# A change to a kernel

A Trainium2 kernel in raw Bass. Each change is traced through the code before it is run; then its result is given, and at the end why.

## The inputs

From the reference program:

~~~python
D_MODEL = 1024
BATCH = 1
SEQ = 512
DEPTH = 1
CHUNK = 64
Q_BLOCK = 128
EPS = 1e-6
NEG_INF = -1e30
N_ATTN_HEADS = 8
HEAD_DIM = D_MODEL // (2 * N_ATTN_HEADS)
V_HEAD_DIM = 2 * HEAD_DIM
QK_WIDTH = N_ATTN_HEADS * 2 * HEAD_DIM
ATTN_WIDTH = N_ATTN_HEADS * V_HEAD_DIM
D_RNN = (5 * D_MODEL) // 4
RNN_BLOCK = 64
N_RNN_BLOCKS = D_RNN // RNN_BLOCK
CONV_WIDTH = 4
RG_C = 8.0
N_BRANCH = 2
IN_SPLITS = (QK_WIDTH, 2 * QK_WIDTH, 2 * QK_WIDTH + ATTN_WIDTH,
             2 * QK_WIDTH + ATTN_WIDTH + D_RNN, 2 * QK_WIDTH + ATTN_WIDTH + 2 * D_RNN)
IN_COLS = 2 * QK_WIDTH + ATTN_WIDTH + 2 * D_RNN + N_BRANCH * D_MODEL
PEER_HEADS = 8
PEER_N_KEYS = 128
PEER_N_EXPERTS = PEER_N_KEYS ** 2
PEER_QDIM = 256
PEER_HALF = PEER_QDIM // 2
PEER_TOPK = 16
PEER_BLOCK = 128
MEM_LEN = 256
HEAD_DIM_2 = 64
ATTN_WIDTH_2 = D_MODEL // 2
N_Q_HEADS = ATTN_WIDTH_2 // HEAD_DIM_2
N_KV_HEADS = N_Q_HEADS // 4
Q_PER_KV = N_Q_HEADS // N_KV_HEADS
WINDOW = 128
BLOCK = 128
def setup_inputs(seed=0):
    out = dict(first_inputs(seed))
    for name, value in second_inputs(seed + 1).items():
        if name != "x":
            out[name + "_2"] = value
    return out
def setup_inputs(seed=0):
    import zlib
    import numpy as np
    out = dict(_drawn_inputs(seed))
    spreads = {}
    factors = {'b_gate': 4.836,
     'q_norm_g': 3.118,
     'k_norm_g': 2.879,
     'lambda_k2': 5.692,
     'subln_g': 2.781,
     'b_rg_a': 8.0,
     'b_rg_x': 8.0,
     'g_ffn1_2': 2.948,
     'g_mix_2': 3.229,
     'g_q_2': 8.0,
     'g_k_2': 8.0,
     'sinks_2': 200.0,
     'b_dw_2': 17.972,
     'g_conv_ln_2': 17.658,
     'b_conv_ln_2': 44.163,
     'g_mem_2': 8.0,
     'g_mq_2': 8.0,
     'g_mk_2': 8.0,
     'g_ffn2_2': 3.291}
    for name, (base, spread) in spreads.items():
        noise = np.random.default_rng([zlib.crc32(name.encode()), seed]).standard_normal(out[name].shape)
        drawn = base * np.exp(spread * noise) if base else spread * noise
        out[name] = jnp.asarray(drawn.astype(out[name].dtype))
    for name, factor in factors.items():
        out[name] = (out[name] * factor).astype(out[name].dtype)
    return out
~~~

## The kernel

This version passes the check below. Parts that the changes do not touch are left out, as marked.

~~~python
from contextlib import ExitStack
import concourse.bass as bass
from concourse import mybir
F32 = mybir.dt.float32
F32R = mybir.dt.float32r
BF16 = mybir.dt.bfloat16
U32 = mybir.dt.uint32
I32 = mybir.dt.int32
ALU = mybir.AluOpType
ACT = mybir.ActivationFunctionType
AX_X = mybir.AxisListType.X
T = 512
D = 1024
EPS = 1e-6
LAM_INIT = 0.2
INV_FREQ = [1.0, 0.1939227432012558, 0.03760603070259094, 0.007292664609849453,
            0.0014142135623842478, 0.00027424818836152554, 5.3182957344688475e-05,
            1.0313385246263351e-05]
PCOLS = {}
def _cols():
    at = 0
    for name, n in (("norm1_g", 8), ("b_gate", 16), ("q_norm_g", 1), ("k_norm_g", 1), ("subln_g", 1),
                    ("conv_w", 40), ("conv_b", 10), ("b_rg_a", 10), ("b_rg_x", 10), ("rg_lambda", 10),
                    ("norm2_g", 8), ("g_ffn1_2", 8), ("g_mix_2", 8), ("g_q_2", 1), ("g_k_2", 1),
                    ("sinks_2", 8), ("w_dw_2", 62), ("b_dw_2", 2), ("g_conv_ln_2", 2),
                    ("b_conv_ln_2", 2), ("g_mem_2", 8), ("g_mq_2", 1), ("g_mk_2", 1), ("g_ffn2_2", 8)):
        PCOLS[name] = at
        at += n
    return at
NP = _cols()
C_ID, C_ONE, C_BLK, C_IOTA, C_PERM, C_MASK2, C_MASK1, C_INVF, C_EPS, C_EPS2, C_HPI, NC_ = (
    0, 128, 256, 384, 512, 640, 896, 960, 961, 962, 963, 964)
FG = [(0, 8), (8, 8), (16, 6)]
def unit_order():
    u = []
    for c in range(0, 12, 2):
        if c < 10:
            u += [("w_in", x + c + i, 1024) for i in range(2) for x in (24, 34)]
        if c:
            u += [("w_rg", c - 2 + i, 256) for i in range(2)]
    for m in range(8):
        u += [("w_in", 52 + m, 1024), ("w_brr", 2 * m, 640), ("w_brr", 2 * m + 1, 640)]
    for h in range(8):
        u += [("w_in", h, 1024), ("w_in", 8 + h, 1024), ("w_in", 16 + h, 1024)]
    for m in range(8):
        u += [("w_in", 44 + m, 1024), ("w_bra", m, 1024)]
    u += [("w_out", m, 1024) for m in range(8)]
    U = [("pu", i, 1024) for i in range(128)]
    for j in range(16):
        u += [("w_pq", j, 1024), U.pop(0), U.pop(0), ("sk", j, 128), U.pop(0)]
        if j % 2:
            u += [U.pop(0) for _ in range(4)]
    u += U
    for g in range(16):
        for half in range(2):
            u += [("pv", (g * 2 + half) * 4 + p, 1024) for p in range(4)]
    for f in ("1", "2"):
        if f == "2":
            u += [("w_mkv", c, 1024) for c in range(4)]
            u += [("w_in2", c, 1024) for c in (4, 5, 6, 8, 7, 9, 0, 1, 2, 3, 10, 11)]
            u += [("w_out2", m, 1024) for m in range(8)]
        for gi in range(4):
            if gi < 3:
                for i in range(FG[gi][0], sum(FG[gi])):
                    u += [("wg" + f, i, 1024), ("wu" + f, i, 1024)]
            if gi > 0:
                u += [("wd" + f, (gi - 1) * 8 + m, FG[gi - 1][1] * 128) for m in range(8)]
    return u
class Queue:
    def __init__(self, sem):
        self.sem, self.items, self.n, self.seen = sem, [], 0, {}
    def wait(self, toks):
        for t in toks:
            if t is None:
                continue
            sem, v = t
            if self.seen.get(id(sem), 0) < v:
                self.seen[id(sem)] = v
                self.items.append((0, sem, v))
    def put(self, f, w=(), inc=True):
        self.wait(w)
        self.items.append((1, f, inc))
        if inc:
            self.n += 1
            return (self.sem, self.n)
        return None
    def emit(self, eng):
        for kind, a, b in self.items:
            if kind == 0:
                eng.wait_ge(a, b)
            elif kind == 2:
                a(eng).then_inc(b, 16)
            elif b:
                a(eng).then_inc(self.sem, 1)
            else:
                a(eng)
class Vec(Queue):
    def tt(self, out, a, b, op, w=()):
        return self.put(lambda e: e.tensor_tensor(out, a, b, op), w)
    def ts(self, out, a, s1, s2, op0, op1=None, w=()):
        if op1 is None:
            return self.put(lambda e: e.tensor_scalar(out, a, s1, None, op0), w)
        return self.put(lambda e: e.tensor_scalar(out, a, s1, s2, op0, op1), w)
    def stt(self, out, a, s, b, op0, op1, w=()):
        return self.put(lambda e: e.scalar_tensor_tensor(out=out, in0=a, scalar=s, in1=b, op0=op0, op1=op1), w)
    def recip(self, out, a, w=()):
        return self.put(lambda e: e.reciprocal(out, a), w)
    def copy(self, out, a, w=()):
        return self.put(lambda e: e.tensor_copy(out, a), w)
    def red(self, out, a, op, w=()):
        return self.put(lambda e: e.tensor_reduce(out, a, AX_X, op), w)
    def max8(self, out, a, w=()):
        return self.put(lambda e: e.max(out, a), w)
    def idx8(self, out, m, a, w=()):
        return self.put(lambda e: e.max_index(out, m, a), w)
    def rep8(self, out, m, a, w=()):
        return self.put(lambda e: e.match_replace(out, m, a, -3.0e38), w)
    def scan(self, out, a, b, w=()):
        return self.put(lambda e: e.tensor_tensor_scan(out, a, b, 0.0, ALU.mult, ALU.add), w)
    def fill(self, out, v, w=()):
        return self.put(lambda e: e.memset(out, v), w)
class Act(Queue):
    logs = False
    def act(self, out, a, func, w=(), scale=1.0, bias=None, acc=None, own=False):
        if func == ACT.Ln or (func == ACT.Exp and not own):
            if not self.logs:
                self.put(lambda e: e.preload_act_table_set("natural_log_exp_and_others"), (), False)
            self.logs = True
        elif func != ACT.Square:
            self.logs = False
        if bias is None:
            if acc is None:
                return self.put(lambda e: e.activation(out, a, func, scale=scale), w)
            return self.put(lambda e: e.activation(out, a, func, scale=scale, accum_out=acc), w)
        if acc is None:
            return self.put(lambda e: e.activation(out, a, func, bias=bias, scale=scale), w)
        return self.put(lambda e: e.activation(out, a, func, bias=bias, scale=scale, accum_out=acc), w)
    def copy(self, out, a, w=()):
        return self.put(lambda e: e.activation(out, a, ACT.Copy), w)
class Ten(Queue):
    def mm(self, out, l, r, start, stop, w=(), inc=False):
        return self.put(lambda e: e.matmul(out, l, r, start=start, stop=stop, skip_group_check=True), w, inc)
    def mm3(self, out, lh, ll, rh, rl, start, stop, w=(), inc=False):
        self.mm(out, lh, rh, start, False, w)
        self.mm(out, lh, rl, False, False)
        return self.mm(out, ll, rh, False, stop, (), inc)
    def tr(self, out, a, ident, w=(), inc=False):
        return self.put(lambda e: e.transpose(out, a, ident), w, inc)
class Sync(Queue):
    def dma(self, out, a, sem, w=()):
        self.wait(w)
        self.items.append((2, lambda e: e.dma_start(out, a), sem[0]))
        sem[1] += 16
        return (sem[0], sem[1])
class Slot:
    def __init__(self, ap, sem=None):
        self.ap, self.free, self.held, self.sem = ap, (), False, sem
    def give(self, *toks):
        assert self.held
        self.held, self.free = False, toks
class Slots:
    def __init__(self, slots):
        self.slots, self.i = slots, 0
    def take(self):
        for _ in range(len(self.slots)):
            s = self.slots[self.i % len(self.slots)]
            self.i += 1
            if not s.held:
                s.held = True
                return s
        raise AssertionError("no free slot")
def f(ap):
    return ap.bitcast(F32)
def build(nc, a, out, stop_after=None, dbg=None):
    with ExitStack() as ctx:
        nsem = [0]
        def sem():
            nsem[0] += 1
            return ctx.enter_context(nc.semaphore(f"s{nsem[0]}"))
        base = 16512
        pos = [base]
        def at(name, cols, dt, offset=None, size=4):
            off = pos[0] if offset is None else offset
            t = nc.alloc_sbuf_tensor_at(name, [128, cols], dt, offset=off)
            if offset is None:
                pos[0] += (cols * size + 31) // 32 * 32
            return t, off
        NRAW, NW = 5, 5
        raw_t, _ = at("raw", NRAW * 1024, F32)
        whl_t, _ = at("whl", NW * 2048, F32R)
        X_t, _ = at("X", 4096, F32)
        H_t, h_off = at("H", 8192, F32R)
        GA_t, _ = at("GA", 8192, F32, offset=h_off)
        S_t, s_off = at("S", 16384, F32R)
        ST_t, _ = at("ST", 16384, F32, offset=s_off)
        scr_t, _ = at("scr", 10 * 512, F32)
        pad_t, _ = at("pad", 2 * 544, F32)
        cst_t, _ = at("cst", NC_, F32)
        prm_t, _ = at("prm", NP, F32)
        cos_t, _ = at("rope", 1024, F32)
        idb_t, _ = at("idb", 128, BF16, size=2)
        m2b_t, _ = at("m2b", 256, BF16, size=2)
        m1b_t, _ = at("m1b", 64, BF16, size=2)
        sm_t, _ = at("sm", 256, F32)
        su_t, _ = at("su", 256, U32)
        assert pos[0] <= nc.sbuf_usable_end
        pb = [ctx.enter_context(nc.psum_tensor(f"pb{i}", [128, 512], F32)) for i in range(8)]
        gd = nc.dram_tensor("gd", [128, 128, 512], F32).ap()
        ad = nc.dram_tensor("ad", [128, 128, 512], F32).ap()
        V, A, P, G, S = Vec(sem()), Act(sem()), Ten(sem()), Vec(sem()), Sync(sem())
        def cst(c, n):
            return cst_t[:, c:c + n]
        def prm(name, i=0, n=1):
            return prm_t[:, PCOLS[name] + i:PCOLS[name] + i + n]
        ident, ones, blk, iota = cst(C_ID, 128), cst(C_ONE, 128), cst(C_BLK, 128), cst(C_IOTA, 128)
        perm, invf, eps, eps2, hpi = cst(C_PERM, 128), cst(C_INVF, 1), cst(C_EPS, 1), cst(C_EPS2, 1), cst(C_HPI, 1)
        X = [X_t[:, 512 * k:512 * k + 512] for k in range(8)]
        Hh = [H_t[:, 512 * k:512 * k + 512] for k in range(8)]
        Hl = [H_t[:, 4096 + 512 * k:4096 + 512 * k + 512] for k in range(8)]
        scr = Slots([Slot(scr_t[:, 512 * i:512 * i + 512], [sem(), 0]) for i in range(10)])
        bank = [Slot(pb[i][:, :]) for i in range(8)]
        units = unit_order()
        wsem = [[sem(), 0] for _ in range(NRAW)]
        raw_free = [() for _ in range(NRAW)]
        part_free = [() for _ in range(NW)]
        st = {"dma": 0, "split": 0, "get": 0}
        landed, parted = {}, {}
        def w_load():
            j = st["dma"]
            if j >= len(units):
                return
            name, i, n = units[j]
            r = j % NRAW
            landed[j] = S.dma(raw_t[:, r * 1024:r * 1024 + n], a[name][i, :, 0:n], wsem[r], w=raw_free[r])
            st["dma"] += 1
# ... lines 236 to 252 left out
        def w_get(name, i, ahead=NW - 1):
            j = st["get"]
            assert units[j][:2] == (name, i), (units[j], name, i)
            while st["split"] < min(j + ahead, len(units)):
                w_split()
            st["get"] += 1
            hi, lo, t = parted.pop(j)
            return hi, lo, t, j
        def w_done(j, tok):
            part_free[j % NW] = (tok,)
        c_sem, p_sem, x_sem = [sem(), 0], [sem(), 0], [[sem(), 0] for _ in range(4)]
        def load_x(w=()):
            return [S.dma(X_t[:, 1024 * i:1024 * i + 1024].rearrange("p (k t) -> p k t", k=2),
                          a["x"][:, 2 * i:2 * i + 2, :], x_sem[i], w=w) for i in range(4)]
        c_in = S.dma(cst_t[:, :], a["cst"], c_sem)
        x_in = load_x()
        p_in = S.dma(prm_t[:, :], a["prm"], p_sem)
        for _ in range(NRAW):
# ... lines 271 to 278 left out
        def sums(chunks, toks, lhs, b, n):
            last = None
            for k, c in enumerate(chunks):
                s = scr.take()
                t = A.act(s.ap[:, 0:n], c, ACT.Square, w=(toks[k],) + tuple(s.free))
                last = P.mm(b.ap[:, 0:n], lhs, s.ap[:, 0:n], k == 0, k == len(chunks) - 1,
                            w=(t,) + (tuple(b.free) if k == 0 else ()), inc=True)
                s.give(last)
            return last
        def rstd(b, n, width, tok, gain=1.0, bias=None):
            r = scr.take()
            t = A.act(r.ap[:, 0:n], b.ap[:, 0:n], ACT.Ln, w=(tok,) + tuple(r.free),
                      scale=gain / width, bias=eps if bias is None else bias)
            b.give(t)
            t = A.act(r.ap[:, 0:n], r.ap[:, 0:n], ACT.Exp, w=(t,), scale=-0.5)
            return r, t
        def norm(chunks, toks, gains, hi, lo, n, free=(), beside=None):
# ... lines 296 to 316 left out
            return res
        def linear(name, i, b, hh, hl, toks, n=T, w=(), start=True, stop=True, kk=8, take=True):
            hi, lo, t, j = w_get(name, i)
            if take:
                assert not b.held
                b.held = True
                w = tuple(w) + tuple(b.free)
            for k in range(kk):
                last = P.mm3(b.ap[:, 0:n], hi[:, 128 * k:128 * k + 128], lo[:, 128 * k:128 * k + 128],
                             hh[k], hl[k], start and k == 0, stop and k == kk - 1,
                             w=((t,) + tuple(w) if k == 0 else ()) + (toks[k],), inc=k == kk - 1)
            w_done(j, last)
            return last
        def linear2(names, bs, hh, hl, toks):
            us = [w_get(n, i, NW - 1 - e) for e, (n, i) in enumerate(names)]
            last = [None, None]
            for k in range(8):
                for e in range(2):
                    hi, lo, t, j = us[e]
                    last[e] = P.mm3(bs[e].ap, hi[:, 128 * k:128 * k + 128], lo[:, 128 * k:128 * k + 128],
                                    hh[k], hl[k], k == 0, k == 7,
                                    w=((t,) + tuple(bs[e].free) if k == 0 else ()) + (toks[k],), inc=k == 7)
            for e in range(2):
                w_done(us[e][3], last[e])
            return last
        def linear_g(name, i, b, hh, hl, toks, n=T, cuts=(4,)):
            hi, lo, t, j = w_get(name, i)
            for k in range(8):
                if k in cuts:
                    yield
                last = P.mm3(b.ap[:, 0:n], hi[:, 128 * k:128 * k + 128], lo[:, 128 * k:128 * k + 128],
                             hh[k], hl[k], k == 0, k == 7,
                             w=((t,) + tuple(b.free) if k == 0 else ()) + (toks[k],), inc=k == 7)
            w_done(j, last)
            return last
        def yield_all(g):
            while True:
                try:
                    next(g)
                except StopIteration as e:
                    return e.value
        def parts(src, hi, lo, w=(), free=()):
            t = A.copy(hi, src, w=tuple(w) + tuple(free))
            return V.tt(lo, src, f(hi), ALU.subtract, w=(t,) + tuple(w))
        x_tok = [x_in[k // 2] for k in range(8)]
        pad = [pad_t[:, 544 * i:544 * i + 544] for i in range(2)]
        pad0 = [V.fill(pad[i][:, 0:32], 0.0) for i in range(2)]
        pad_free = [(), ()]
        h1 = norm(X, x_tok, [prm("norm1_g", k) for k in range(8)], Hh, Hl, T,
                  beside=lambda: [w_split() for _ in range(2)])
# ... lines 367 to 415 left out
        rh = [S_t[:, 512 * c:512 * c + 512] for c in range(10)]
        rl = [S_t[:, 5120 + 512 * c:5120 + 512 * c + 512] for c in range(10)]
# ... lines 418 to 421 left out
        r_tok = [None] * 10
        cv_free = [()] * 4
        staged = {}
        def rnn_in(c):
            i = c % 2
            b, by = bank[i], bank[2 + i]
            if c == 0:
                for z in (b, by):
                    z.held = True
                t, ty = linear2((("w_in", 24), ("w_in", 34)), (b, by), Hh, Hl, h1)
            else:
                t = linear("w_in", 24 + c, b, Hh, Hl, h1)
            t = A.copy(pad[i][:, 32:544], b.ap, w=(t,) + tuple(pad_free[i]) + (pad0[i],))
            b.give(t)
            cv = rhf[c]
            wv = [prm("conv_w", 4 * c + j) for j in range(4)]
            t = V.ts(cv, pad[i][:, 32:544], wv[3], prm("conv_b", c), ALU.mult, ALU.add, w=(t,))
            for j in (2, 1, 0):
                t = V.stt(cv, pad[i][:, 29 + j:541 + j], wv[j], cv, ALU.mult, ALU.add, w=(t,))
            pad_free[i] = (t,)
            pt = parts(cv, cvh[c % 4], cvl[c % 4], w=(t,), free=cv_free[c % 4])
            if c:
                ty = linear("w_in", 34 + c, by, Hh, Hl, h1)
            gt = A.act(rlf[c], by.ap, ACT.Gelu_apprx_tanh, w=(ty,))
            by.give(gt)
            staged[c] = (pt, gt)
        def rnn_out(pair):
            s = {}
            for c in pair:
                pt, gt = staged[c]
                hi, lo, wt, j = w_get("w_rg", c)
                br, bx = bank[4 + 2 * (c % 2)], bank[5 + 2 * (c % 2)]
                br.held = bx.held = True
                ch, cl = cvh[c % 4], cvl[c % 4]
                tr = P.mm3(br.ap, hi[:, 0:128], lo[:, 0:128], ch, cl, True, True,
                           w=(wt, pt) + tuple(br.free), inc=True)
                tx = P.mm3(bx.ap, hi[:, 128:256], lo[:, 128:256], ch, cl, True, True,
                           w=tuple(bx.free), inc=True)
                w_done(j, tx)
                cv_free[c % 4] = (tx,)
                r, g, m = scr.take(), scr.take(), scr.take()
                t = A.act(r.ap, br.ap, ACT.Sigmoid, w=(tr,) + tuple(r.free), bias=prm("b_rg_a", c))
                br.give(t)
                t2 = A.act(g.ap, bx.ap, ACT.Sigmoid, w=(tx,) + tuple(g.free), bias=prm("b_rg_x", c))
                bx.give(t2)
                tm = A.act(m.ap, r.ap, ACT.Tanh, w=(t,) + tuple(m.free), scale=nsp[:, c:c + 1])
                gx = V.tt(g.ap, g.ap, rhf[c], ALU.mult, w=(t2, pt))
                s[c] = [r, g, m, tm, gx]
            for c in pair:
                r, g, m, tm, gx = s[c]
                ta = A.act(r.ap, r.ap, ACT.Exp, w=(tm,), scale=nsp[:, c:c + 1], own=True)
                t = A.act(rhf[c], r.ap, ACT.Square, w=(ta, gx))
                t = V.stt(m.ap, rhf[c], 1.0, m.ap, ALU.add, ALU.mult, w=(t,))
                s[c][3:] = [ta, t]
            for c in pair:
                r, g, m, ta, t = s[c]
                t = A.act(m.ap, m.ap, ACT.Sqrt, w=(t,), scale=-1.0)
                t = V.tt(g.ap, g.ap, m.ap, ALU.mult, w=(t,))
                t = V.scan(rhf[c], r.ap, g.ap, w=(t, ta))
                r.give(t)
                g.give(t)
                m.give(t)
                t = V.tt(rlf[c], rlf[c], rhf[c], ALU.mult, w=(t, staged[c][1]))
                t = A.copy(rh[c], rlf[c], w=(t,))
                s[c] = t
            for c in pair:
                r_tok[c] = V.tt(rl[c], rlf[c], f(rh[c]), ALU.subtract, w=(s[c],))
        for c in range(0, 10, 2):
            rnn_in(c)
            rnn_in(c + 1)
            if c:
                rnn_out((c - 2, c - 1))
        rnn_out((8, 9))
        m_tok = []
        for m in range(8):
            bg, bo = bank[m % 2], bank[2 + m % 2]
            t = linear("w_in", 52 + m, bg, Hh, Hl, h1)
            s = scr.take()
            tg = A.act(s.ap, bg.ap, ACT.Sigmoid, w=(t,) + tuple(s.free), bias=prm("b_gate", 8 + m))
            bg.give(tg)
            linear("w_brr", 2 * m, bo, rh[0:5], rl[0:5], r_tok[0:5], kk=5, stop=False)
            t = linear("w_brr", 2 * m + 1, bo, rh[5:10], rl[5:10], r_tok[5:10], kk=5, start=False, take=False)
            rn_last = t
            t = V.tt(X[m], bo.ap, s.ap, ALU.mult, w=(t, tg, h1[m]))
            bo.give(t)
            s.give(t)
            m_tok.append(t)
        def region(o, n):
            return S_t[:, o:o + n]
        def regionf(o, n):
            return ST_t[:, o:o + n]
        oh = [region(512 * h, 512) for h in range(8)]
        ol = [region(4096 + 512 * h, 512) for h in range(8)]
        ohf = [regionf(512 * h, 512) for h in range(8)]
        olf = [regionf(4096 + 512 * h, 512) for h in range(8)]
        qk = [[region(8192 + 2048 * i + 512 * j, 512) for j in range(4)] for i in range(2)]
        qkf = [[regionf(8192 + 2048 * i + 512 * j, 512) for j in range(4)] for i in range(2)]
        vv = [[region(12288 + 1024 * i + 512 * j, 512) for j in range(2)] for i in range(2)]
        vvf = [[regionf(12288 + 1024 * i + 512 * j, 512) for j in range(2)] for i in range(2)]
        dts = Slots([Slot([region(14336 + 1024 * i + 512 * j, 512) for j in range(2)]) for i in range(2)])
        for s in dts.slots:
            s.free = (rn_last,)
        qk_free = [(rn_last,), (rn_last,)]
        vv_free = [(rn_last,), (rn_last,)]
        pbank = Slots([bank[0], bank[1]])
        sbank = Slots([Slot([bank[2], bank[3]]), Slot([bank[4], bank[5]])])
        for s in sbank.slots:
            s.free = tuple(t for b in s.ap for t in b.free)
# ... lines 530 to 533 left out
        def group_sums(sq, tok, lhs, n=T):
            b = pbank.take()
            t = P.mm(b.ap[:, 0:n], lhs, sq[:, 0:n], True, True, w=(tok,) + tuple(b.free), inc=True)
            return b, t
        def root(b, t, width, gain=1.0, bias=None, n=T):
            return rstd(b, n, width, t, gain, bias)
        def scaled(r, t, gain, xf, n=T):
            t = V.stt(xf[:, 0:n], xf[:, 0:n], gain, r.ap[:, 0:n], ALU.mult, ALU.mult, w=(t,))
            r.give(t)
            return t
        def parts_in_place(hi, lo, lof, t, w=()):
            t = A.copy(hi, lof, w=(t,) + tuple(w))
            return V.tt(lo, lof, f(hi), ALU.subtract, w=(t,))
        def raw_and_squares(b, t, xf, sqf, free, n=T):
            t1 = A.copy(xf[:, 0:n], b.ap[:, 0:n], w=(t,) + tuple(free))
            t2 = A.act(sqf[:, 0:n], b.ap[:, 0:n], ACT.Square)
            b.give(t2)
            return t2
        def rows_of(xf, t, hi, lo, n=4):
            b = pbank.take()
            for k in range(n):
                tt = P.tr(b.ap[:, 128 * k:128 * k + 128], xf[:, 128 * k:128 * k + 128], ident,
                          w=(t,) + (tuple(b.free) if k == 0 else ()), inc=k == n - 1)
            t = parts(b.ap[:, 0:128 * n], hi, lo, w=(tt,))
            b.give(t)
            return t
# ... lines 560 to 563 left out
        def o_norms(b_and_r):
            for h, r, t in b_and_r:
                t = scaled(r, t, prm("subln_g"), olf[h])
                o_tok[h] = parts_in_place(oh[h], ol[h], olf[h], t)
        def o_roots():
            res = []
            while o_wait:
                h, t = o_wait.pop(0)
                b, t = group_sums(ohf[h], t, ones)
                r, t = root(b, t, 128, gain=1.0 / 0.64, bias=eps2)
                res.append((h, r, t))
            return res
        def proj():
            for h in range(8):
                i = h % 2
                q_h, q_l, k_h, k_l = qk[i]
                qf, kf = (qkf[i][1], qkf[i][0]), (qkf[i][3], qkf[i][2])
                b = pbank.take()
                t = yield from linear_g("w_in", h, b, Hh, Hl, h1)
                while past["scores"] < h - 2:
                    yield
                tq = raw_and_squares(b, t, qf[0], qf[1], qk_free[i])
                yield
                b = pbank.take()
                t = yield from linear_g("w_in", 8 + h, b, Hh, Hl, h1)
                tk = raw_and_squares(b, t, kf[0], kf[1], qk_free[i])
                yield
                bv = pbank.take()
                lv = linear_g("w_in", 16 + h, bv, Hh, Hl, h1, cuts=(2, 5))
                next(lv)
                rs = []
                for x, sq in ((tq, qf[1]), (tk, kf[1])):
                    b, t = group_sums(sq, x, blk)
                    rs.append(root(b, t, 64))
                ors = o_roots()
                next(lv)
                t1 = scaled(*rs[0], prm("q_norm_g"), qf[0])
                t2 = scaled(*rs[1], prm("k_norm_g"), kf[0])
                t1 = parts_in_place(q_h, q_l, qf[0], t1)
                t2 = parts_in_place(k_h, k_l, kf[0], t2)
                ready[h] = [t1, t2, None]
                yield
                t = yield from lv
                while past["values"] < h - 2:
                    yield
                t = A.copy(vvf[i][1], bv.ap, w=(t,) + vv_free[i])
                bv.give(t)
                o_norms(ors)
                yield
                ready[h][2] = rows_of(vvf[i][1], t, vv[i][0], vv[i][1])
        class Item:
            pass
        def first_scores(it):
            h, qb = it.h, it.qb
            while h not in ready:
                next(side)
            tq, tk = ready[h][0:2]
            q_h, q_l, k_h, k_l = qk[h % 2]
            n = it.n = 128 * (qb + 1)
            sb = sbank.take()
            for c in range(2):
                b, r = sb.ap[c].ap, slice(64 * c, 64 * c + 64)
                P.mm3(b[:, 0:n], q_h[r, 128 * qb:128 * qb + 128], q_l[r, 128 * qb:128 * qb + 128],
                      k_h[r, 0:n], k_l[r, 0:n], True, False, w=(tq, tk) + tuple(sb.free))
                t = P.mm(b[:, n - 64:n], idb_t[:, :], m1b_t[:, :], False, True, w=(masks,), inc=True)
            if qb == 3:
                qk_free[h % 2] = (t,)
                past["scores"] = h
            soft(it, sb, t, n, None)
# ... lines 633 to 654 left out
        def first_weigh(it):
            rc, sm = it.small.ap[:, 16:18], it.small.ap[:, 8:10]
            n = it.n
            t = V.recip(rc, sm, w=(it.t,))
            t = V.tt(rc[:, 1:2], rc[:, 1:2], neglam, ALU.mult, w=(t,))
            p0, p1 = it.p
            t = V.ts(p1.ap[:, 0:n], p1.ap[:, 0:n], rc[:, 1:2], None, ALU.mult, w=(t,))
            t = V.stt(p0.ap[:, 0:n], p0.ap[:, 0:n], rc[:, 0:1], p1.ap[:, 0:n], ALU.mult, ALU.add, w=(t,))
            p1.give(t)
            it.small.give(t)
            it.t = t
        def first_turn(it):
            n = it.qb + 1
            for k in range(n):
                ks = slice(128 * k, 128 * k + 128)
                t = P.tr(tbank.ap[:, ks], it.p[0].ap[:, ks], ident,
                         w=(it.t,) + (tuple(tbank.free) if k == 0 else ()), inc=k == n - 1)
            it.p[0].give(t)
            d = it.d = dts.take()
            it.t = parts(tbank.ap[:, 0:128 * n], d.ap[0][:, 0:128 * n], d.ap[1][:, 0:128 * n], w=(t,),
                         free=tuple(d.free))
            tbank.free = (it.t,)
        def first_values(it):
# ... lines 678 to 688 left out
            if qb == 3:
                vv_free[i] = (t,)
                past["values"] = h
                t1 = A.copy(olf[h], obank.ap, w=(t, rn_last))
                t1 = A.act(ohf[h], obank.ap, ACT.Square)
                obank.free = (t1,)
                o_wait.append((h, t1))
        def pipeline(items, fns, step):
            scores, weigh, turn, values = fns
            for n in range(len(items) + 2):
                if n >= 2:
                    turn(items[n - 2])
                if 1 <= n <= len(items):
                    weigh(items[n - 1])
                if n < len(items):
                    scores(items[n])
                step()
                if n >= 2:
                    values(items[n - 2])
                step()
        side = proj()
        items = []
        for h in range(8):
            for qb in range(4):
                it = Item()
                it.h, it.qb = h, qb
                items.append(it)
        pipeline(items, (first_scores, first_weigh, first_turn, first_values), lambda: next(side, None))
        for _ in side:
            pass
        o_norms(o_roots())
        for s in sbank.slots:
            for b in s.ap:
                b.free = tuple(s.free)
        mh, ml = ([region(8192 + 512 * m, 512) for m in range(8)],
                              [region(12288 + 512 * m, 512) for m in range(8)])
        g_tok = []
        for m in range(8):
            bg, bo = bank[m % 2], bank[2 + m % 2]
            t = linear("w_in", 44 + m, bg, Hh, Hl, h1)
            s = scr.take()
            tg = A.act(s.ap, bg.ap, ACT.Sigmoid, w=(t,) + tuple(s.free), bias=prm("b_gate", m))
            bg.give(tg)
            t = linear("w_bra", m, bo, oh, ol, o_tok)
            last_bra = t
            t = V.tt(s.ap, bo.ap, s.ap, ALU.mult, w=(t, tg))
            bo.give(t)
            t = V.tt(s.ap, s.ap, X[m], ALU.add, w=(t, m_tok[m]))
            t = parts(s.ap, mh[m], ml[m], w=(t,), free=tuple(vv_free[0]) + tuple(vv_free[1]) + tuple(qk_free[1]))
            s.give(t)
            g_tok.append(t)
        x_back = load_x((g_tok[7],))
        x1 = []
        for m in range(8):
            b = bank[m % 2]
            t = linear("w_out", m, b, mh, ml, g_tok)
            t2 = V.tt(X[m], X[m], b.ap, ALU.add, w=(t, x_back[m // 2]))
            b.give(t2)
            x1.append(t2)
        last_out = t
        def finish(toks):
            tt = S.dma(out.rearrange("(k p) t -> p k t", p=128),
                       X_t[:, :].rearrange("p (k t) -> p k t", k=8), x_sem[0], w=tuple(toks))
            S.wait((tt,))
        def peer():
            h2 = norm(X, x1, [prm("norm2_g", k) for k in range(8)], Hh, Hl, T)
            ST = ST_t[:, :]
            spill = []
            ub = Slots([bank[0], bank[1]])
            G1 = Slots([bank[4], bank[5], bank[2], bank[3]])
            AHEAD, KEEP = 3, 9
# ... lines 760 to 908 left out
                def put_away():
                    q, b, p = full.pop(0)
                    so = stages.slots[q // 16 % 2]
                    g = q % 16
                    t = A.copy(so.ap[:, :, 4 * g:4 * g + 4].rearrange("p i u -> p u i"),
                               b.ap.rearrange("p (u i) -> p u i", u=4), w=(p,) + tuple(so.free))
                    b.give(t)
                    so.free = ()
                    if g == 15:
                        tb = q // 16
                        t = S.dma(gd[:, :, 64 * tb:64 * tb + 64].rearrange("i p t -> p i t"), so.ap, so.sem, w=(t,))
                        so.free = (t,)
# ... lines 921 to 946 left out
            def u_steps(n):
                for _ in range(n):
                    next(uc, None)
# ... lines 950 to 961 left out
            def ga_load(p):
                s = ga[p % 4]
                S.dma(s.ap[0].rearrange("p (i t) -> p i t", i=2),
                      gd[2 * p:2 * p + 2, :, :].rearrange("i p t -> p i t"), s.sem,
                      w=tuple(s.free) + tuple(gdone) + (spill[2 * p], spill[2 * p + 1]))
                t = S.dma(s.ap[1].rearrange("p (i t) -> p i t", i=2),
                          ad[2 * p:2 * p + 2, :, :].rearrange("i p t -> p i t"), s.sem)
                loads.append((s, t))
# ... lines 970 to 981 left out
            def weigh(g):
                w_ = wac[g % 2]
                res = []
                for p in range(4):
                    s, t = loads.pop(0)
                    t = V.tt(s.ap[1], s.ap[0], s.ap[1], ALU.mult, w=(t,))
                    t = parts(s.ap[1], w_.ap[0][:, 1024 * p:1024 * p + 1024],
                              w_.ap[1][:, 1024 * p:1024 * p + 1024], w=(t,), free=tuple(w_.free))
                    s.free = (t,)
                    if 4 * g + p + 4 < 64:
                        ga_load(4 * g + p + 4)
                    res.append(t)
                    yield
                toks[g] = res
# ... lines 996 to 1028 left out
        def u_last(q):
            return (q.sem, q.n)
# ... lines 1031 to 1097 left out
        def mixer(xt):
# ... lines 1099 to 1134 left out
            def turned_by_position(tok, xf, n7):
                t3 = P.mm(n7.ap, perm, xf, True, True, w=(tok,) + tuple(n7.free), inc=True)
                s = scr.take()
                t4 = V.tt(s.ap, n7.ap, cos_t[:, 512:1024], ALU.mult, w=(t3, rope_tok) + tuple(s.free))
                n7.give(t4)
                t2 = V.tt(xf, xf, cos_t[:, 0:512], ALU.mult, w=(t3,))
                t2 = V.tt(xf, xf, s.ap, ALU.add, w=(t2, t4))
                s.give(t2)
                return t2
            cy = []
            for c in range(2):
                b = pbank.take()
                t = yield_all(linear_g("w_in2", 6 + c, b, Hh, Hl, hx))
                b2 = pbank.take()
                if c == 0:
                    kt = scaled(*kr, prm("g_k_2"), klf)
                t2 = yield_all(linear_g("w_in2", 8 + c, b2, Hh, Hl, hx))
                s = scr.take()
                ts_ = A.act(s.ap, b2.ap, ACT.Sigmoid, w=(t2,) + tuple(s.free))
                b2.give(ts_)
                tp = V.tt(pad[c][:, 32:544], s.ap, b.ap, ALU.mult, w=(t, ts_) + tuple(pad_free[c]))
                b.give(tp)
                s.give(tp)
                cy.append(tp)
                if c == 0:
                    kt = turned_by_position(kt, klf, pbank.take())
                    k_tok = parts_in_place(kh, kl, klf, kt)
                    v_tok = rows_of(vlf, tv0, vh, vl)
            def q_proj(i):
                b = pbank.take()
                t = yield from linear_g("w_in2", (0, 1, 2, 3, 10, 11)[i], b, Hh, Hl, hx, cuts=(3, 6))
                qd = qs.take()
                q_h, q_l, qhf, qlf = qd.ap
                t = raw_and_squares(b, t, qlf, qhf, qd.free)
                yield
                b, t = group_sums(qhf, t, blk)
                r, t = root(b, t, 64)
                yield
                t = scaled(r, t, prm("g_q_2") if i < 4 else prm("g_mq_2"), qlf)
                yield
                if i < 4:
                    t = turned_by_position(t, qlf, pbank.take())
                    yield
                queries[i] = (qd, parts_in_place(q_h, q_l, qlf, t))
                yield
            queries = {}
            mk_tok, mv_tok = [None] * 2, [None] * 2
            def mem_keys():
                for c in range(2):
                    b, t = group_sums(mkhf[c], tmk[c], blk, n=256)
                    r, t = root(b, t, 64, n=256)
                    yield
                    t = scaled(r, t, prm("g_mk_2"), mklf[c], n=256)
                    mk_tok[c] = parts_in_place(mkh[c], mkl[c], mklf[c], t)
                    mv_tok[c] = rows_of(mvlf[c], tmk[2 + c], mvh[c], mvl[c], n=2)
                    yield
            def conv():
                toks = []
                for c in range(2):
                    y, t = ylf[4 + c], cy[c]
                    wd = [prm("w_dw_2", 31 * c + j) for j in range(31)]
                    t = V.ts(y, pad[c][:, 32:544], wd[30], prm("b_dw_2", c), ALU.mult, ALU.add,
                             w=(t, mem_done))
                    for j in range(30):
                        t = V.stt(y, pad[c][:, 2 + j:514 + j], wd[j], y, ALU.mult, ALU.add, w=(t,))
                        if j % 2:
                            yield
                    toks.append(t)
                b = pbank.take()
                for c in range(2):
                    p = P.mm(b.ap, ones, ylf[4 + c], c == 0, c == 1, w=(toks[c],) + tuple(b.free), inc=True)
                yield
                for c in range(2):
                    y = ylf[4 + c]
                    t = V.stt(y, b.ap, -1.0 / 256, y, ALU.mult, ALU.add, w=(p,))
                    toks[c] = A.act(yhf[4 + c], y, ACT.Square, w=(t, mem_done))
                b.give(t)
                yield
                b = pbank.take()
                for c in range(2):
                    p = P.mm(b.ap, ones, yhf[4 + c], c == 0, c == 1, w=(toks[c],) + tuple(b.free), inc=True)
                r, rt = root(b, p, 256)
                yield
                for c in range(2):
                    y = ylf[4 + c]
                    t = V.stt(y, y, prm("g_conv_ln_2", c), r.ap, ALU.mult, ALU.mult, w=(rt,))
                    t1 = A.act(y, y, ACT.Silu, w=(t,), bias=prm("b_conv_ln_2", c))
                    y_tok[4 + c] = parts_in_place(yh[4 + c], yl[4 + c], y, t1)
                r.give(t)
            vt = ([vh[:, 128 * k:128 * k + 128] for k in range(4)], [vl[:, 128 * k:128 * k + 128] for k in range(4)])
            def chain(*gens):
                for g in gens:
                    yield from g
            side2 = chain(mem_keys(), *(q_proj(i) for i in range(1, 6)))
            cv = conv()
            for _ in q_proj(0):
                next(cv)
            for s in sbank.slots:
                s.free = tuple(t for b in s.ap for t in b.free)
            def second_scores(it):
                i, qb = it.i, it.qb
                while i not in queries:
                    next(side2)
                qd, q_tok = queries[i]
                it.local = i < 4
# ... lines 1240 to 1243 left out
                else:
                    while mk_tok[i - 4] is None:
                        next(side2)
                    k2, kt2 = (mkh[i - 4], mkl[i - 4]), mk_tok[i - 4]
# ... lines 1248 to 1261 left out
            def second_weigh(it):
                rc, sm, sk_ = it.small.ap[:, 16:18], it.small.ap[:, 8:10], it.small.ap[:, 12:14]
                n, t = it.n, it.t
                if it.local:
                    t = V.tt(sm, sm, sk_, ALU.add, w=(t,))
                t = V.recip(rc, sm, w=(t,))
                for e in range(2):
                    p = it.p[e].ap[:, 0:n]
                    t1 = V.ts(p, p, rc[:, e:e + 1], None, ALU.mult, w=(t,))
                it.small.give(t1)
                it.t = t1
# ... lines 1273 to 1281 left out
                def v2(z):
                    return z.rearrange("p (e k) -> p e k", e=2)[:, :, 0:it.n]
# ... lines 1284 to 1286 left out
            def second_values(it):
                i, qb, d = it.i, it.qb, it.d
                if it.local:
                    vals_, vtk = vt, v_tok
                else:
                    c = i - 4
                    vals_ = tuple([z[c][:, 128 * k:128 * k + 128] for k in range(2)] for z in (mvh, mvl))
                    vtk = mv_tok[c]
                nb = it.n // 128
                half = qb % 2
                for e in range(2):
                    ocol = 256 * half + 128 * e
                    for k in range(nb):
                        vi = it.lo_k // 128 + k
                        cs = slice(256 * e + 128 * k, 256 * e + 128 * k + 128)
                        t = P.mm3(obank.ap[:, ocol:ocol + 128], vals_[0][vi], vals_[1][vi],
                                  d.ap[0][:, cs], d.ap[1][:, cs], k == 0, k == nb - 1,
                                  w=(it.t, vtk) + o_free[half], inc=k == nb - 1)
                d.give(t)
                row = it.row
                qs_ = slice(128 * qb, 128 * qb + 128)
                A.copy(ylf[row][0:64, qs_], obank.ap[0:64, 256 * half:256 * half + 128], w=(t, mem_done))
                t = A.copy(ylf[row][64:128, qs_], obank.ap[64:128, 256 * half + 128:256 * half + 256])
                o_free[half] = (t,)
                if qb == 3:
                    y_tok[row] = parts_in_place(yh[row], yl[row], ylf[row], t, w=(mem_done,))
            items = []
# ... lines 1314 to 1318 left out
            def step2():
                next(side2, None)
                next(cv, None)
            pipeline(items, (second_scores, second_weigh, second_turn, second_values), step2)
# ... lines 1323 to 1354 left out
        def _(eng):
            S.emit(eng)
        @block.scalar
        def _(eng):
            A.emit(eng)
        @block.vector
        def _(eng):
            V.emit(eng)
        @block.gpsimd
        def _(eng):
            G.emit(eng)
        @block.tensor
        def _(eng):
            P.emit(eng)
def _layout(inputs):
# ... lines 1370 to 1372 left out
    def tiles(w):
        k, n = w.shape
        return np.ascontiguousarray(
            w.reshape(k // 128, 128, n // 128, 128).transpose(2, 1, 0, 3).reshape(n // 128, 128, k))
    def cols(v):
        v = v.reshape(-1)
        if v.size < 128:
            v = np.tile(v, 128 // v.size)
        return v.reshape(-1, 128).T
# ... lines 1382 to 1387 left out
    d["w_in"] = tiles(z["w_in"][0])
# ... lines 1389 to 1397 left out
    d["w_bra"] = tiles(z["w_br_attn"][0])
# ... lines 1399 to 1408 left out
        wd = tiles(z[f"w_{nm}_down_2"][0])
# ... lines 1410 to 1421 left out
    def setc(name, v):
        p[:, PCOLS[name]:PCOLS[name] + v.shape[1]] = v
# ... lines 1424 to 1450 left out
def kernel(**inputs):
# ... lines 1452 to 1457 left out
    for name, v in _layout(inputs).items():
        v = _np.ascontiguousarray(v)
        arrays[f"in_{name}"] = v
        args[name] = nc.dram_tensor(f"in_{name}", v.shape, _mybir.dt.from_np(v.dtype), kind="ExternalInput").ap()
    out = nc.dram_tensor("out_x", (D, T), F32, kind="ExternalOutput").ap()
# ... lines 1463 to 1466 left out
~~~

## The check

Each version is built for the chip and then run in the instruction-level simulator with its race detector on. The run must end, and the outputs must be finite and agree with the reference within bounds. A version can fail by a data race, a semaphore race, a deadlock, NaN or inf, wrong values, a read of memory that it has not written, or a refusal by the build. The simulator fills memory that was never written with NaN and refuses most reads of bytes that still belong to an earlier tile.

## Change 1, to the kernel above

~~~diff
--- before.py
+++ after.py
@@ -31,19 +31,24 @@
 C_ID, C_ONE, C_BLK, C_IOTA, C_PERM, C_MASK2, C_MASK1, C_INVF, C_EPS, C_EPS2, C_HPI, NC_ = (
     0, 128, 256, 384, 512, 640, 896, 960, 961, 962, 963, 964)
 FG = [(0, 8), (8, 8), (16, 6)]
+EARLY = 2
 def unit_order():
     u = []
     for c in range(0, 12, 2):
         if c < 10:
             u += [("w_in", x + c + i, 1024) for i in range(2) for x in (24, 34)]
+        if 0 < c < 10:
+            u += [("w_in", 50 + c + i, 1024) for i in range(2)]
         if c:
             u += [("w_rg", c - 2 + i, 256) for i in range(2)]
+    u += [("w_brr", 2 * m, 640) for m in range(4)] + [("w_in", 44 + h, 1024) for h in range(EARLY)]
     for m in range(8):
-        u += [("w_in", 52 + m, 1024), ("w_brr", 2 * m, 640), ("w_brr", 2 * m + 1, 640)]
+        u += [("w_brr", 2 * m, 640)] * (m > 3) + [("w_brr", 2 * m + 1, 640)]
     for h in range(8):
         u += [("w_in", h, 1024), ("w_in", 8 + h, 1024), ("w_in", 16 + h, 1024)]
+        u += [("w_in", 44 + h, 1024)] * (h >= EARLY)
     for m in range(8):
-        u += [("w_in", 44 + m, 1024), ("w_bra", m, 1024)]
+        u += [("w_bra", m, 1024)]
     u += [("w_out", m, 1024) for m in range(8)]
     U = [("pu", i, 1024) for i in range(128)]
     for j in range(16):
@@ -207,6 +212,7 @@
         pb = [ctx.enter_context(nc.psum_tensor(f"pb{i}", [128, 512], F32)) for i in range(8)]
         gd = nc.dram_tensor("gd", [128, 128, 512], F32).ap()
         ad = nc.dram_tensor("ad", [128, 128, 512], F32).ap()
+        gates = nc.dram_tensor("gates", [16, 128, 512], F32).ap()
         V, A, P, G, S = Vec(sem()), Act(sem()), Ten(sem()), Vec(sem()), Sync(sem())
         def cst(c, n):
             return cst_t[:, c:c + n]
@@ -445,6 +451,18 @@
             gt = A.act(rlf[c], by.ap, ACT.Gelu_apprx_tanh, w=(ty,))
             by.give(gt)
             staged[c] = (pt, gt)
+        gate_out, gate_in = [None] * 16, {}
+        def gate_load(m):
+            s = scr.take()
+            gate_in[m] = (s, S.dma(s.ap, gates[m, :, :], s.sem, w=tuple(s.free) + (gate_out[m],)))
+        def rnn_gate(m):
+            b = bank[4 + 2 * (m % 2)]
+            t = linear("w_in", 52 + m, b, Hh, Hl, h1)
+            s = scr.take()
+            t = A.act(s.ap, b.ap, ACT.Sigmoid, w=(t,) + tuple(s.free), bias=prm("b_gate", 8 + m))
+            b.give(t)
+            gate_out[m] = S.dma(gates[m, :, :], s.ap, s.sem, w=(t,))
+            s.give(gate_out[m])
         def rnn_out(pair):
             s = {}
             for c in pair:
@@ -490,22 +508,40 @@
             rnn_in(c)
             rnn_in(c + 1)
             if c:
+                rnn_gate(c - 2)
+                rnn_gate(c - 1)
                 rnn_out((c - 2, c - 1))
+        for m in range(2):
+            gate_load(m)
         rnn_out((8, 9))
+        def brr_first(m):
+            linear("w_brr", 2 * m, bank[m % 4], rh[0:5], rl[0:5], r_tok[0:5], kk=5, stop=False)
+        def attn_gate(h, b):
+            t = yield from linear_g("w_in", 44 + h, b, Hh, Hl, h1)
+            s = scr.take()
+            t = A.copy(s.ap, b.ap, w=(t,) + tuple(s.free))
+            b.give(t)
+            gate_out[8 + h] = S.dma(gates[8 + h, :, :], s.ap, s.sem, w=(t,))
+            s.give(gate_out[8 + h])
+        for m in range(4):
+            brr_first(m)
+        for h in range(EARLY):
+            bank[4 + h].held = True
+            yield_all(attn_gate(h, bank[4 + h]))
         m_tok = []
         for m in range(8):
-            bg, bo = bank[m % 2], bank[2 + m % 2]
-            t = linear("w_in", 52 + m, bg, Hh, Hl, h1)
-            s = scr.take()
-            tg = A.act(s.ap, bg.ap, ACT.Sigmoid, w=(t,) + tuple(s.free), bias=prm("b_gate", 8 + m))
-            bg.give(tg)
-            linear("w_brr", 2 * m, bo, rh[0:5], rl[0:5], r_tok[0:5], kk=5, stop=False)
+            bo = bank[m % 4]
+            s, tg = gate_in.pop(m)
+            if m > 3:
+                brr_first(m)
             t = linear("w_brr", 2 * m + 1, bo, rh[5:10], rl[5:10], r_tok[5:10], kk=5, start=False, take=False)
             rn_last = t
             t = V.tt(X[m], bo.ap, s.ap, ALU.mult, w=(t, tg, h1[m]))
             bo.give(t)
             s.give(t)
             m_tok.append(t)
+            if m < 6:
+                gate_load(m + 2)
         def region(o, n):
             return S_t[:, o:o + n]
         def regionf(o, n):
@@ -611,6 +647,9 @@
                 o_norms(ors)
                 yield
                 ready[h][2] = rows_of(vvf[i][1], t, vv[i][0], vv[i][1])
+                yield
+                if h >= EARLY:
+                    yield from attn_gate(h, pbank.take())
         class Item:
             pass
         def first_scores(it):
@@ -716,6 +755,8 @@
         pipeline(items, (first_scores, first_weigh, first_turn, first_values), lambda: next(side, None))
         for _ in side:
             pass
+        for m in range(3):
+            gate_load(8 + m)
         o_norms(o_roots())
         for s in sbank.slots:
             for b in s.ap:
@@ -724,11 +765,9 @@
                               [region(12288 + 512 * m, 512) for m in range(8)])
         g_tok = []
         for m in range(8):
-            bg, bo = bank[m % 2], bank[2 + m % 2]
-            t = linear("w_in", 44 + m, bg, Hh, Hl, h1)
-            s = scr.take()
-            tg = A.act(s.ap, bg.ap, ACT.Sigmoid, w=(t,) + tuple(s.free), bias=prm("b_gate", m))
-            bg.give(tg)
+            bo = bank[2 + m % 2]
+            s, tg = gate_in.pop(8 + m)
+            tg = A.act(s.ap, s.ap, ACT.Sigmoid, w=(tg,), bias=prm("b_gate", m))
             t = linear("w_bra", m, bo, oh, ol, o_tok)
             last_bra = t
             t = V.tt(s.ap, bo.ap, s.ap, ALU.mult, w=(t, tg))
@@ -736,6 +775,8 @@
             t = V.tt(s.ap, s.ap, X[m], ALU.add, w=(t, m_tok[m]))
             t = parts(s.ap, mh[m], ml[m], w=(t,), free=tuple(vv_free[0]) + tuple(vv_free[1]) + tuple(qk_free[1]))
             s.give(t)
+            if m < 5:
+                gate_load(11 + m)
             g_tok.append(t)
         x_back = load_x((g_tok[7],))
         x1 = []
@@ -1193,10 +1234,10 @@
                 for c in range(2):
                     y, t = ylf[4 + c], cy[c]
                     wd = [prm("w_dw_2", 31 * c + j) for j in range(31)]
-                    t = V.ts(y, pad[c][:, 32:544], wd[30], prm("b_dw_2", c), ALU.mult, ALU.add,
+                    t = G.ts(y, pad[c][:, 32:544], wd[30], prm("b_dw_2", c), ALU.mult, ALU.add,
                              w=(t, mem_done))
                     for j in range(30):
-                        t = V.stt(y, pad[c][:, 2 + j:514 + j], wd[j], y, ALU.mult, ALU.add, w=(t,))
+                        t = G.stt(y, pad[c][:, 2 + j:514 + j], wd[j], y, ALU.mult, ALU.add, w=(t,))
                         if j % 2:
                             yield
                     toks.append(t)
@@ -1301,7 +1342,7 @@
                         cs = slice(256 * e + 128 * k, 256 * e + 128 * k + 128)
                         t = P.mm3(obank.ap[:, ocol:ocol + 128], vals_[0][vi], vals_[1][vi],
                                   d.ap[0][:, cs], d.ap[1][:, cs], k == 0, k == nb - 1,
-                                  w=(it.t, vtk) + o_free[half], inc=k == nb - 1)
+                                  w=(it.t, vtk) + o_free[0] + o_free[1], inc=k == nb - 1)
                 d.give(t)
                 row = it.row
                 qs_ = slice(128 * qb, 128 * qb + 128)
~~~

### Trace

1. The diff, hunk by hunk.
- `unit_order`: adds `EARLY = 2`, moves `w_in` 52..59 into the recurrent pairs, puts four `w_brr` first halves and `w_in` 44, 45 before the merge, and puts `w_in` 46..51 after each head.
- `gates`: new DRAM tensor [16,128,512] F32.
- `rnn_gate`, `gate_load`: banks 4 and 6, `scr` slots and their `sem`.
- After the recurrent loop: two loads, `brr_first` on banks 0..3, `attn_gate` on banks 4, 5.
- Merge loop: `bo = bank[m % 4]`, gate read back from DRAM.
- `proj`: one more yield and `attn_gate` on a `pbank` slot.
- After the pipeline: three loads. The final loop applies Sigmoid in place to the loaded slot.
- `conv`: 31 taps per channel chunk move from V to G.
- `second_values`: the matmul waits on both `o_free` halves.

2. Unit order against `w_get`, which asserts the name.
- c=0: list 24,34,25,35; code `rnn_in(0)`, `rnn_in(1)` gives the same.
- c=2: list 26,36,27,37, then 50+2=52, 53, then `w_rg` 0,1. The code runs `rnn_gate(0)` (52+0), `rnn_gate(1)`, `rnn_out((0,1))`. These agree.
- c=8: 58, 59, against `rnn_gate(6)`, `rnn_gate(7)`.
- c=10: no gate on either side, `w_rg` 8, 9.
- Next: `w_brr` 0,2,4,6 and `w_in` 44,45. For m=0..3 only 2m+1; for m=4, 8 then 9; for m=7, 14 then 15.
- `proj`: h=0 takes 0,8,16; h=2 takes 2,10,18,46; h=7 ends with 51. Then `w_bra` 0..7. The lists agree throughout.

3. Could a split ahead reuse a part slot too early? `w_get(j)` splits up to j+4, whose slot (j+4)%5 belongs to unit j-1, so `w_done(j-1)` must have run. In `proj`, `t = yield from lv` ends before `attn_gate` begins, and `attn_gate` ends before the next head's `linear_g`. `brr_first` and `linear` are sequential. The body of `w_split` is left out, but the required precedence holds.

4. Banks in the recurrent part. `rnn_gate(0)` uses bank 4 and `rnn_gate(1)` bank 6. `linear` asserts `not b.held` and waits `b.free`; `b.give(t)` follows the sigmoid. `rnn_out` then waits `br.free` before its matmul. At c=8 bank 4 carries the free token of `rnn_out((4,5))`. PE writes and ScalarE reads of one bank are therefore separated.

5. Four open accumulations. `brr_first(0..3)` starts groups in banks 0,1,2,3, one bank each. The Trainium skill's PSUM page says a first matmul clears bits over its own bank and the quadrants written. Does another start strike an open group? The early attention gates start in banks 4 and 5. At m=4 bank 0 is started again after `bo.give(t)` at m=0, and `linear` waits on that V token. No open group is cleared.

6. Handing banks to attention. Banks 4, 5 are marked held, `attn_gate` calls `b.give(t)` with the ScalarE copy token, and `sbank` free lists are computed later from `b.free`. The first score matmul waits on those copies. Banks 0, 1 carry the tokens of m=4, m=5 and enter `pbank`.

7. Slot accounting for `scr` (10). Loads 0 and 1 hold two while `rnn_out((8,9))` holds six: eight. Each early `attn_gate` takes and returns one. In the merge loop m=0 pops 0, gives, loads 2; m=5 loads 7; m=7 loads none, so nothing stays held. After attention, loads 8, 9, 10 hold three; m=0 loads 11 and m=4 loads 15. `gate_in.pop(8+m)` always finds its key.

8. Do DMA stores race with slot reuse? A store waits `w=(t,)` on ScalarE and the slot is given with `gate_out[m]`. The next printed users wait `s.free`, as in `w=(toks[k],) + tuple(s.free)`, `tuple(r.free)` and `tuple(m.free)`. `soft`, which also takes slots, is left out, and its wait cannot be read.

9. DRAM read after write. `gates[m]` is written only by its store. `gate_load` waits `tuple(s.free) + (gate_out[m],)`, which carries the full multiple of 16. The Trainium skill's DMA page says only the full increment means the data has landed, and queue order does not substitute. That wait is present for all sixteen indices: 0..7 stored by c=8, 8 and 9 before the merge, 10..15 by the drained `side`.

10. Can a slot semaphore have two DMAs in flight? Say slot k stores (16), then loads (32). The load waits either that store's token directly or a compute token whose producer waited it. The second increments cannot begin before the first sixteen arrive, so a wait at 16 cannot be met by a mixture.

11. Deadlock on the sync queue? A store now blocks later weight loads until its sigmoid (for gates 8..15 its copy) is done. That sigmoid or copy needs a linear whose unit was split earlier, from a DMA placed earlier on S. Every token waited on was created by an earlier `put` or `dma` in program order, and each queue is in order, so no cycle can form.

12. Generator progress. `attn_gate` holds one of two `pbank` slots across its yield; every other printed `pbank` user in this phase sits in the same generator or after it is drained. `ready[h]` for head h still needs only `past` values of h-2 and h-3, which the pipeline has reached at item 4h. The extra yields delay but do not block.

13. Removed work in the final loop. The old `w_in` 44+m linears read Hh late; the last reader of Hh now sits in `attn_gate(7)`, still before `w_out`, `x1` and the next `norm`. `mh`, `ml` overwrite qk and vv regions only after the V product, which waited on `w_bra`, placed on P after all attention matmuls. The raw gate is stored as F32 and Sigmoid with `b_gate` m is applied after reload, so values match.

14. Convolution on G. `pad[c]` and the tap columns are SBUF, as is y, so no PSUM operand reaches GpSimd. The first `G.ts` waits `cy[c]`, a V token whose count covers the zero fill, and `mem_done`. Each `G.stt` waits its predecessor, satisfying the GPSIMD page's warning that consecutive Pool instructions are no barrier.
- Does a later consumer lose V order? `P.mm(..., w=(toks[c],) ...)` now waits G; `V.stt(y, b.ap, ...)` waits p, hence G.
- No printed later write touches `pad`.
- Is `scalar_tensor_tensor` accepted on GpSimd? The Trainium skill does not say; `G` is a `Vec` object with this method, but its printed uses do not show this call. This stays a residual risk.

15. `second_values`: `+ o_free[0] + o_free[1]` joins tuples, as `+ o_free[half]` did, and adds an earlier token only. PE now also waits for ScalarE's read of the other half of the same bank. No later token is named.

16. Weighing. Unit order, banks, slots and DRAM dependencies all close on printed lines. The riskiest new access is the gate round trip through DRAM, closed by `w=tuple(s.free) + (gate_out[m],)`. The one unproved point is build acceptance of the Pool instruction, which ranks ahead of hidden waits in `soft`. The forecast is that the version passes, with a build refusal as the main alternative.

Verdict before the run: it passes the check (chance of passing: 73 in 100).

### Result

The version was refused by the build.

~~~text
ValueError: I-11541: Engine Pool is invalid for TensorScalarPtr instruction. Must be DVE. A scalar_tensor_tensor runs only on the Vector engine (DVE), and the compiler refuses the program. Use nc.vector.scalar_tensor_tensor
  line 1404, in build: @block.gpsimd
  line 1406, in _: G.emit(eng)
  line 99, in emit: a(eng).then_inc(self.sem, 1)
  line 110, in <lambda>: return self.put(lambda e: e.scalar_tensor_tensor(out=out, in0=a, scalar=s, in1=b, op0=op0, op1=op1), w)
~~~

## Trying a fix

Step 14 left this open and step 16 named it: I-11541 refuses `scalar_tensor_tensor` on Pool, reached through the kernel's `G.emit` and the changed `t = G.stt(...)` line. Pool must form each tap by separate multiply and add; idle `yhf[4 + c]` can hold the product.

~~~diff
--- before.py
+++ after.py
@@ -1238,5 +1238,6 @@
                              w=(t, mem_done))
                     for j in range(30):
-                        t = G.stt(y, pad[c][:, 2 + j:514 + j], wd[j], y, ALU.mult, ALU.add, w=(t,))
+                        t = G.ts(yhf[4 + c], pad[c][:, 2 + j:514 + j], wd[j], None, ALU.mult, w=(t,))
+                        t = G.tt(y, y, yhf[4 + c], ALU.add, w=(t,))
                         if j % 2:
                             yield
~~~

No `G.stt` remains printed. The first `G.ts` was queued ahead of the refused call and passed emission. Each of the patch's Pool calls waits its predecessor, and Square overwrites `yhf[4 + c]` only after V, P and G. The product region is now written earlier, though after `mem_done`; a left-out user of it, or a later refusal of Pool's pointer scalars, would break this. Faults elsewhere in change 1 may have been hidden. A pass is likely. Chance of passing: 77 in 100.

The patched version passed the check.

The run confirms that the build accepts `tensor_scalar` and `tensor_tensor` on Pool and that the outputs agree; the patched version was not run on a chip. The patch cures the fault and keeps the taps on Pool. It gives up the fused call: each of the thirty taps after the first is now two Pool instructions. "Idle" guessed at left-out users of `yhf`; the run reported no conflict. No other printed `G.stt` needs mending.

## Why change 1 failed

The rule that decides the case comes from the message: a `scalar_tensor_tensor` runs only on the Vector engine. `G` is a `Vec` queue, so the method exists, but the stored lambda calls whatever engine `emit` receives. Before the change the taps were safe because they sat on `V`, which is emitted on the Vector engine.

On a chip. The build refuses this version, so no program exists and nothing reaches a chip.

On a chip. The build refuses this version, so no program exists and nothing reaches a chip.

The trace in hindsight. Step 14 asked the right question, "Is `scalar_tensor_tensor` accepted on GpSimd?", but left it as "a residual risk". It checked memory and ordering on Pool without settling whether the engine takes the instruction. Step 16 then ranked a refusal as the main alternative to a pass, although it would be met before any run and on every schedule.

The printed code offered a warning: every printed `stt` call before the change goes to `V`, and `Vec.stt` only forwards to the engine given to `emit`, so a shared Python class is no evidence of legality. Before the change the printed lines contain no compute call on `G` at all.

Step 3 also miscounts by one, without harm. The loop `while st["split"] < min(j + ahead, len(units))` with `ahead=NW - 1` stops after unit j+3, whose slot (j+3)%5 belonged to unit j-2. The need is `w_done(j-2)`, and the precedence that the step shows is more than enough.

Step 6 names the wrong item, also without harm, where it says that the first score matmul waits on the copies out of banks 4 and 5. The first slot of `sbank` is banks 2 and 3, so the first item waits on the tokens of the merge there, and the second item, which takes banks 4 and 5, waits on the copies.

The patched version keeps the gate, bank and wait hunks, and its run showed no second fault.

To carry over. When a change moves a call from the Vector queue to the Pool queue, check each instruction kind against what Pool accepts, since a shared wrapper class offers methods the engine refuses. A `scalar_tensor_tensor` must stay on the Vector engine; to put its work on Pool, a multiply and add can, as here, be split into a `tensor_scalar` and a `tensor_tensor`.
